# Double-buffering the rope staging: two `pre` and two `rot` buffers, rope steps moved one quarter earlier, first scores one quarter later

A Trainium2 kernel in raw Bass, reviewed for correctness before it was run.

## The reference

~~~python
import jax, jax.numpy as jnp
from jax import lax
import numpy as np
D_MODEL = 1024
BATCH = 1
SEQ = 4096
DEPTH = 1
CHUNK = 64
HEAD_DIM = 64
A_Q_HEADS = 8
A_KV_HEADS = 2
A_GROUP = A_Q_HEADS // A_KV_HEADS
A_WINDOW = 128
A_BACK_CHUNKS = A_WINDOW // CHUNK - 1
A_WIDTH = A_Q_HEADS * HEAD_DIM
A_KV_WIDTH = A_KV_HEADS * HEAD_DIM
B_HEADS = 8
B_BACK_CHUNKS = 8
B_MAX_REL = 128
B_WIDTH = B_HEADS * HEAD_DIM
N_BRANCHES = 2
ROT_DIM = HEAD_DIM // 4
ROPE_THETA = 500000.0
EPS = 1e-5
NEG_INF = -1e30
IN_SPLITS = [A_WIDTH, A_KV_WIDTH, A_KV_WIDTH, A_WIDTH,
             B_WIDTH, B_WIDTH, B_WIDTH, B_WIDTH,
             D_MODEL, D_MODEL]
IN_TOTAL = int(sum(IN_SPLITS))
kernel_name = "hybrid_swa_sink_chunked_relpos_block"
def rms_norm(x, g):
    xf = x.astype(jnp.float32)
    y = xf * lax.rsqrt(jnp.mean(xf * xf, axis=-1, keepdims=True) + EPS)
    return (y * g.astype(jnp.float32)).astype(x.dtype)
def partial_rope(t, pos):
    half = ROT_DIM // 2
    inv_freq = jnp.power(jnp.float32(ROPE_THETA),
                         -jnp.arange(0, ROT_DIM, 2, dtype=jnp.float32) / ROT_DIM)
    ang = pos.astype(jnp.float32)[:, None] * inv_freq[None, :]
    cos = jnp.cos(ang)[None, :, None, :]
    sin = jnp.sin(ang)[None, :, None, :]
    tf = t.astype(jnp.float32)
    x1, x2, rest = tf[..., :half], tf[..., half:ROT_DIM], tf[..., ROT_DIM:]
    out = jnp.concatenate([x1 * cos - x2 * sin, x2 * cos + x1 * sin, rest], axis=-1)
    return out.astype(t.dtype)
def to_chunks(t):
    b, s = t.shape[0], t.shape[1]
    return t.reshape(b, s // CHUNK, CHUNK, *t.shape[2:])
def key_band(t, n_back):
    tc = to_chunks(t)
    nc = tc.shape[1]
    tp = jnp.pad(tc, ((0, 0), (n_back, 0), (0, 0), (0, 0), (0, 0)))
    band = jnp.stack([tp[:, j:j + nc] for j in range(n_back + 1)], axis=2)
    return band.reshape(tc.shape[0], nc, (n_back + 1) * CHUNK, *tc.shape[3:])
def band_valid(nc, n_back):
    offs = jnp.repeat(jnp.arange(n_back + 1) - n_back, CHUNK)
    return (jnp.arange(nc)[:, None] + offs[None, :]) >= 0
def swa_sink_attention(q, k, v, sinks):
    b, s = q.shape[0], q.shape[1]
    nc = s // CHUNK
    qc = to_chunks(q).reshape(b, nc, CHUNK, A_KV_HEADS, A_GROUP, HEAD_DIM)
    kb = key_band(k, A_BACK_CHUNKS)
    vb = key_band(v, A_BACK_CHUNKS)
    logits = jnp.einsum('bnqhgd,bnkhd->bnhgqk', qc, kb).astype(jnp.float32)
    logits = logits * (HEAD_DIM ** -0.5)
    valid = band_valid(nc, A_BACK_CHUNKS)
    logits = jnp.where(valid[None, :, None, None, None, :], logits, NEG_INF)
    sk = sinks.astype(jnp.float32).reshape(A_KV_HEADS, A_GROUP)[None, None, :, :, None, None]
    m = jnp.maximum(jnp.max(logits, axis=-1, keepdims=True), sk)
    p = jnp.exp(logits - m)
    probs = p / (jnp.sum(p, axis=-1, keepdims=True) + jnp.exp(sk - m))
    o = jnp.einsum('bnhgqk,bnkhd->bnqhgd', probs.astype(v.dtype), vb)
    return o.reshape(b, s, A_WIDTH)
def chunked_relpos_attention(q, k, v, rel_bias):
    b, s = q.shape[0], q.shape[1]
    nc = s // CHUNK
    band_len = (B_BACK_CHUNKS + 1) * CHUNK
    qc = to_chunks(q)
    kb = key_band(k, B_BACK_CHUNKS)
    vb = key_band(v, B_BACK_CHUNKS)
    logits = jnp.einsum('bnqhd,bnkhd->bnhqk', qc, kb).astype(jnp.float32)
    logits = logits * (HEAD_DIM ** -0.5)
    dist = B_BACK_CHUNKS * CHUNK + jnp.arange(CHUNK)[:, None] - jnp.arange(band_len)[None, :]
    idx = jnp.clip(dist, -B_MAX_REL, B_MAX_REL) + B_MAX_REL
    bias = rel_bias.astype(jnp.float32)[:, idx]
    logits = logits + bias[None, None]
    valid = band_valid(nc, B_BACK_CHUNKS)
    logits = jnp.where(valid[None, :, None, None, :], logits, NEG_INF)
    probs = jax.nn.softmax(logits, axis=-1)
    o = jnp.einsum('bnhqk,bnkhd->bnqhd', probs.astype(v.dtype), vb)
    return o.reshape(b, s, B_WIDTH)
def setup_inputs(seed: int = 0) -> dict:
    key = jax.random.key(seed)
    ks = jax.random.split(key, 12)
    f32 = jnp.float32
    x = jax.random.normal(ks[0], (BATCH, SEQ, D_MODEL), f32)
    norm_g = 1.0 + 0.02 * jax.random.normal(ks[1], (DEPTH, D_MODEL), f32)
    w_in = jax.random.normal(ks[2], (DEPTH, D_MODEL, IN_TOTAL), f32) * D_MODEL ** -0.5
    a_sinks = 0.5 * jax.random.normal(ks[3], (DEPTH, A_Q_HEADS), f32)
    b_rel_bias = 0.1 * jax.random.normal(ks[4], (DEPTH, B_HEADS, 2 * B_MAX_REL + 1), f32)
    w_br_a = jax.random.normal(ks[5], (DEPTH, A_WIDTH, D_MODEL), f32) * A_WIDTH ** -0.5
    w_br_b = jax.random.normal(ks[6], (DEPTH, B_WIDTH, D_MODEL), f32) * B_WIDTH ** -0.5
    gate_bias = 0.02 * jax.random.normal(ks[7], (DEPTH, N_BRANCHES, D_MODEL), f32)
    w_out = jax.random.normal(ks[8], (DEPTH, D_MODEL, D_MODEL), f32) * D_MODEL ** -0.5
    final_g = 1.0 + 0.02 * jax.random.normal(ks[9], (D_MODEL,), f32)
    return {"x": x, "norm_g": norm_g, "w_in": w_in, "a_sinks": a_sinks,
            "b_rel_bias": b_rel_bias, "w_br_a": w_br_a, "w_br_b": w_br_b,
            "gate_bias": gate_bias, "w_out": w_out, "final_g": final_g}
def reference(x, norm_g, w_in, a_sinks, b_rel_bias, w_br_a, w_br_b, gate_bias, w_out, final_g):
    b, s, _ = x.shape
    pos = jnp.arange(s)
    split_pts = list(np.cumsum(IN_SPLITS)[:-1])
    for layer in range(DEPTH):
        h = rms_norm(x, norm_g[layer])
        proj = jnp.einsum('bsd,de->bse', h, w_in[layer])
        (qa, ka, va, za, qb, kb, vb, zb, ga, gb) = jnp.split(proj, split_pts, axis=-1)
        qa = partial_rope(qa.reshape(b, s, A_Q_HEADS, HEAD_DIM), pos)
        ka = partial_rope(ka.reshape(b, s, A_KV_HEADS, HEAD_DIM), pos)
        va = va.reshape(b, s, A_KV_HEADS, HEAD_DIM)
        ya = swa_sink_attention(qa, ka, va, a_sinks[layer]) * jax.nn.silu(za)
        qb = qb.reshape(b, s, B_HEADS, HEAD_DIM)
        kb = kb.reshape(b, s, B_HEADS, HEAD_DIM)
        vb = vb.reshape(b, s, B_HEADS, HEAD_DIM)
        yb = chunked_relpos_attention(qb, kb, vb, b_rel_bias[layer]) * jax.nn.silu(zb)
        ya = jnp.einsum('bsw,wd->bsd', ya, w_br_a[layer])
        yb = jnp.einsum('bsw,wd->bsd', yb, w_br_b[layer])
        merged = (jax.nn.sigmoid(ga + gate_bias[layer, 0]) * ya
                  + jax.nn.sigmoid(gb + gate_bias[layer, 1]) * yb)
        x = x + jnp.einsum('bsd,de->bse', merged, w_out[layer])
    return rms_norm(x, final_g)
_drawn_inputs = setup_inputs
def setup_inputs(seed=0):
    import zlib
    import numpy as np
    out = dict(_drawn_inputs(seed))
    spreads = {}
    factors = {'norm_g': 8.0, 'a_sinks': 8.0, 'b_rel_bias': 8.0, 'gate_bias': 8.0, 'final_g': 2.85}
    for name, (base, spread) in spreads.items():
        noise = np.random.default_rng([zlib.crc32(name.encode()), seed]).standard_normal(out[name].shape)
        drawn = base * np.exp(spread * noise) if base else spread * noise
        out[name] = __import__('jax').numpy.asarray(drawn.astype(out[name].dtype))
    for name, factor in factors.items():
        out[name] = (out[name] * factor).astype(out[name].dtype)
    return out
~~~

## The kernel before

This version passed the check below.

Parts that the change does not touch are left out, as marked.

~~~python
import concourse.bass as bass
from concourse import mybir
import numpy as np
FP32 = mybir.dt.float32
FP32R = mybir.dt.float32r
BF16 = mybir.dt.bfloat16
ALU = mybir.AluOpType
ACT = mybir.ActivationFunctionType
AX = mybir.AxisListType
P = 128
D = 1024
KT = D // P
SEQ = 4096
BLK = 512
TT = BLK // P
NBLK = SEQ // BLK
HD = 64
HALF_ROT = HD // 8
PAIRS = 4
SETS = 2 * PAIRS
CHUNK = 64
A_KEYS = 2 * P
B_KEYS = 5 * P
B_HALF = B_KEYS // 2
BACK = B_KEYS // P - 1
NEG = -1e30
EPS = 1e-5
SCALE = HD ** -0.5
ORDER = [0, 4, 1, 5, 2, 6, 3, 7]
POS = {s: n for n, s in enumerate(ORDER)}
A_TURNS = [[(0, 0), (1, 0)], [(0, 1), (1, 1)], [(0, 2), (1, 2)], [(0, 3), (1, 3), (0, -1), (1, -1)]]
B_TURNS = [[(0, -1)], [(1, -1)], [(0, 0)], [(1, 0)], [(0, -2)], [(1, -2)], [(0, 1)], [(1, 1)],
           [(0, -3), (1, -3)], [(0, 2), (1, 2)], [(0, -4), (1, -4), (0, 3), (1, 3)]]
A_BURSTS = [[0], [1], [2], [3, -1]]
B_BURSTS = [[-1], [0], [-2], [1], [-3], [2], [-4, 3]]
A_OUT = (0, 1, 1, 0)
B_OUT = (0, 1, 0, 1, 0, 0, 1, 0, 0, 1, 0)
RING = 4
# ... lines 39 to 56 left out
def weight_tiles():
    names = "k0 q0 v0 k4 q4 z0 q1 z4 k5 q5 z1 q2 z5 k6 q6 z2 q3 z6 k7 q7 z3 z7"
    tiles = [("vt", kk) for kk in range(O_TILES)] + [(t[0], int(t[1])) for t in names.split()]
    for d in range(AHEAD):
        tiles += [("ga", d), ("gb", d)]
# ... lines 62 to 66 left out
AHEAD = 3
HALVES = 2
O_TILES = KT // HALVES
V_BANK = 1
SQUARED_AT = (4, 5, 8, 10)
SPREAD_AT = 12
BROADCAST_AT = 17
NORMED_AT = 18
TILES = weight_tiles()
NW = len(TILES)
assert NW % 2 == 0 and len(set(TILES)) == NW
O_BANKED = 2
A_BEATS = "T0 F G T1 V0 F H D T2 V1 S0 F E0 T3 V2 F S1 V3 F E1 F F S2 F E2 F F S3 F E3 F"
B_BEATS = "F T0 F G T1 F H D T2 V0 F T3 F T4 V1 S0 F T5 E0 F T6 V2 S1 F T7 E1 F T8 V3 S2 F T9 E2 V4 S3 T10 F E3 V5 F V6"
BEATS_QUARTERS = 12
NORM_AFTER = 4
EARLY = 1
ROW_PARTS = 4
SPLIT_AT = (3, 1)
KEPT = range(PAIRS - 1, SETS)
QUARTERS = 4
def block_plan():
    plan = []
    def tile(name, n):
        i = TILES.index((name, n))
        return [[("mm", i, c)] for c in range(QUARTERS - 1)] + [[("mm", i, QUARTERS - 1), ("job", name, n)]]
    def tiles(first, last):
        return [g for t in TILES[TILES.index(first):TILES.index(last) + 1] for g in tile(*t)]
    q, v, k4 = tile("q", 0), tile("v", 0), tile("k", 4)
    lead = [[("mm", n, c)] for n in range(O_TILES) for c in range(QUARTERS)]
    lead[0] = [("claim_v",), *lead[0]]
    lead[-1] = [*lead[-1], ("v_out",)]
    lead += [*tile("k", 0), q[0], [*q[1], ("rope_in_k", 0)], q[2], [("rope_k", 0), *q[3]],
             v[0], [*v[1], ("rope_in", 0)], v[2], [("rope", 0), *v[3]], [("turn_v", 0), *k4[0]], *k4[1:], *tile("q", 4)]
    for t in range(TT):
        at_ = QUARTERS * O_TILES + 15 + t
        lead[at_] = [("scores", 0, t), *lead[at_], ("exps", 0, t)]
        lead[2 * t + 1] = [*lead[2 * t + 1], ("square", t)]
        lead[2 * t + 7] = [*lead[2 * t + 7], ("finish", t)]
        lead[2 * t + 11] = [*lead[2 * t + 11], ("store", t)]
    for steps in lead:
        plan += steps
    fill = tiles(("z", 0), ("gb", AHEAD - 1))
    first_fill = TILES.index(("z", 0))
    for i in range(first_fill, TILES.index(("gb", AHEAD - 1)) + 1):
        name, s = TILES[i]
        at_ = QUARTERS * (i - first_fill + 1)
        if name == "q" and s < PAIRS:
            fill[at_] = [*fill[at_], ("rope_in", s)]
            fill[at_ + 3] = [("rope", s), *fill[at_ + 3]]
    fill += [[("mm", TILES.index(("br", 0)), 0)], [("mm", TILES.index(("br", 0)), 1), ("job", "ya", 0)]]
    for n, s in enumerate(ORDER):
        nxt = ORDER[n + 1] if n + 1 < SETS else None
        quarters = 0
        for beat in (A_BEATS if s < PAIRS else B_BEATS).split():
            kind, no = beat[0], int(beat[1:] or 0)
            if kind == "F":
                quarters += 1
                steps = fill.pop(0) if fill else []
                plan += steps
                open_ = any(x[0] == "mm" and (x[2] in (1, 2) or TILES[x[1]][0] == "br") for x in steps)
                if quarters >= NORM_AFTER and open_ and ("norm", s) not in plan:
                    plan.append(("norm", s))
            elif kind == "T":
                plan.append(("turn_p", s, no))
            elif kind == "V":
                plan.append(("values", s, no))
            elif kind == "S" and nxt is not None:
                plan.append(("scores", nxt, no))
            elif kind == "E" and nxt is not None:
                plan.append(("exps", nxt, no))
                if no == TT - 1 and nxt in KEPT:
                    plan.append(("keep_k", nxt))
            elif kind == "D":
# ... lines 141 to 150 left out
    plan += [("gate", ORDER[-1]), ("gate_rest", ORDER[-1])]
    early = tile("ga", AHEAD)[:EARLY]
    for steps in early:
        plan += steps
# ... lines 155 to 200 left out
PLAN = block_plan()
def check_plan():
    assert [step[1] for step in PLAN if step[:1] == ("mm",) and step[2] == 0] == list(range(NW))
USES_ACC = ("job", "turn_v", "norm")
# ... lines 205 to 207 left out
BRANCH = (("job", "ya"), ("job", "yb"))
JOB = numbered([s for s in PLAN if s[:2] not in BRANCH], USES_ACC)
NJOB = len(JOB)
# ... lines 211 to 233 left out
WHERE, ON_BANK = accumulators()
ROPE_NO = numbered(PLAN, ("rope_k", "rope"))
NROPE = PAIRS + 1
KEEP_NO = numbered(PLAN, ("keep_k", "keep_v"))
NKEEP = len(KEEP_NO)
NUNIT = 2 * SETS * TT
NTILE = SETS * TT
# ... lines 241 to 249 left out
FIRST_TURN, FIRST_ON = turn_table(True)
TURN, TURN_ON = turn_table(False)
# ... lines 252 to 255 left out
def check_ring():
    for first, table in ((True, FIRST_TURN), (False, TURN)):
        done, at_ = {}, {}
        for i, step in enumerate(PLAN):
            if step[0] == "values":
                for turn in turns_for(step[1], step[2], first):
                    done[turn] = i
            elif step[0] == "turn_p":
                at_[step[1:]] = i
        order = list(table)
        for k, turn in enumerate(order):
            assert k < RING or done[order[k - RING]] < at_[turn], (first, turn)
check_ring()
def program(nc, x, x_t, w, near, far, sinks, norm_g, final_g, gate_b, rope_tab, eye, out):
    off = [(nc.sbuf_base + 63) // 64 * 64]
    def at(name, shape, dt, offset):
        return nc.alloc_sbuf_tensor_at(name, shape, dt, offset=offset)
    def sb(name, shape, dt=FP32):
        size = int(np.prod(shape[1:])) * (2 if dt == BF16 else 4)
        here = off[0]
        off[0] += (size + 63) // 64 * 64
        return at(name, shape, dt, here)
    h_hi = sb("h_hi", [P, KT, BLK], FP32R)
    h_lo = sb("h_lo", [P, KT, BLK], FP32R)
# ... lines 280 to 290 left out
    z = [z0, sb("z1", [P, BLK])]
    junk = at("junk", [P, D], BF16, z1_at)
    y_at = off[0]
    y_hi = sb("y_hi", [P, SETS, BLK], FP32R)
    y_lo = sb("y_lo", [P, SETS, BLK], FP32R)
    rows = at("rows", [P, TT, D], FP32, y_at)
    xt = at("xt", [P, KT, BLK], FP32, y_at + 4 * KT * BLK)
    m_at = off[0]
    m_hi = sb("m_hi", [P, KT, BLK], FP32R)
    m_lo = sb("m_lo", [P, KT, BLK], FP32R)
    probs_b = [at(f"probs_b{i}", [P, TT, B_KEYS], FP32, m_at + 4 * TT * B_KEYS * i) for i in range(2)]
    pt_at = m_at + 8 * TT * B_KEYS
    probs_t = [at(f"probs_t{i}", [P, BLK], FP32, pt_at + 4 * BLK * i) for i in range(RING)]
    pa_at = pt_at + 4 * BLK * RING
    assert pa_at + 4 * TT * A_KEYS <= off[0]
    y_lo_at = y_at + 4 * SETS * BLK
    pre = at("pre", [P, BLK], FP32, y_lo_at + 4 * BLK * 3)
    bias = sb("bias", [P, 9, A_KEYS])
    x_in0_at = off[0]
    x_in = [sb("x_in0", [P, D]), at("x_in1", [P, D], FP32, q_at)]
    probs_a = [at("probs_a0", [P, TT, A_KEYS], FP32, pa_at), at("probs_a1", [P, TT, A_KEYS], FP32, x_in0_at)]
    g_in = sb("g_in", [P, KT])
    g_out = sb("g_out", [P, D])
    cs = sb("cs", [P, 2, BLK])
    th = sb("th", [P, 2 * AHEAD, BLK])
    gate = sb("gate", [P, BLK])
    part_at = off[0]
    part = sb("part", [P, BLK])
    turned = at("turned", [P, BLK], FP32, part_at)
    whole_at = off[0]
    whole = sb("whole", [P, BLK])
    spread = at("spread", [P, TT, P], FP32, whole_at)
    ident = sb("ident", [P, P])
    rot = sb("rot", [P, BLK])
    far_sb = sb("far_sb", [P, 8])
    sink_sb = sb("sink_sb", [P, 8])
    gb_raw = sb("gb_raw", [P, 2 * KT])
    gb_half = sb("gb_half", [P, 2 * KT])
    sums = sb("sums", [P, 2, 2 * TT])
    negm = sb("negm", [P, 2, 2 * TT])
    mx = sb("mx", [P, 2])
    esink = sb("esink", [P, 2 * TT])
    den = sb("den", [P, 2 * TT])
    rden = sb("rden", [P, 2 * TT])
    ssq = sb("ssq", [P, 2, TT])
    var = sb("var", [P, 2, TT])
    rstd = sb("rstd", [P, 2, TT])
    mhalf = sb("mhalf", [P, TT])
    assert off[0] <= nc.sbuf_usable_end, (off[0], nc.sbuf_usable_end)
    acc = [nc.alloc_psum_tensor(f"acc{i}", [P, BLK], FP32) for i in range(2)]
    sc = [nc.alloc_psum_tensor(f"sc{i}", [P, 2, BLK], FP32) for i in range(2)]
    ps_pt = nc.alloc_psum_tensor("ps_pt", [P, BLK], FP32)
    ps_o = nc.alloc_psum_tensor("ps_o", [P, BLK], FP32)
# ... lines 344 to 364 left out
    xt_in = [sem(f"xt_in{i}") for i in range(2)]
    h_done = sem("h_done")
    o_used = sem("o_used")
    v_used = sem("v_used")
    v_out = [sem("v_out_act"), sem("v_out_dve")]
    o_full = sem("o_full")
    rows_added = sem("rows_added")
    scores_full = sem("scores_full")
    scores_shaped = sem("scores_shaped")
    max_ready = sem("max_ready")
    neg_ready = sem("neg_ready")
    probs_ready = sem("probs_ready")
    pt_full = sem("pt_full")
    pt_out = [sem("pt_out_act"), sem("pt_out_dve")]
    pair_valued = sem("pair_valued")
    rope_swapped = sem("rope_swapped")
    rope_cos = sem("rope_cos")
    rope_sin = sem("rope_sin")
    rope_done = sem("rope_done")
    cs_in = sem("cs_in")
    z_tanh = sem("z_tanh")
    sink_exp = sem("sink_exp")
    den_ready = sem("den_ready")
    rden_ready = sem("rden_ready")
    rows_ready = sem("rows_ready")
    y_whole = sem("y_whole")
    y_hi_done = sem("y_hi_done")
    y_done = sem("y_done")
    m_whole = sem("m_whole")
    m_hi_done = sem("m_hi_done")
    m_done = sem("m_done")
    kept = sem("kept")
    x_came = [sem(f"x_came{i}") for i in range(2)]
    x_ssq = sem("x_ssq")
# ... lines 399 to 408 left out
    pool_waited = sem("pool_waited")
    zeroed = sem("zeroed")
    c_dve = sem("c_dve")
    N_CONSTS = 5
    ADDED = HALVES * TT - O_BANKED
# ... lines 414 to 419 left out
    def split_at(step):
        half = SPLIT_AT.index(step[2])
        return step[1] + 2 - half, half
    def wait_full(eng, b, step):
# ... lines 424 to 450 left out
    NEARLY = sum(early_half(n) for n in range(NW))
    def wait_tile_used(eng, b, n, half):
# ... lines 453 to 459 left out
        elif name == "vt":
            eng.wait_ge(v_used, b * O_TILES + (idx + 1))
        elif name == "o":
            part_, kk = divmod(idx, O_TILES)
            if kk == O_TILES - 1:
                eng.wait_ge(o_full, b * (HALVES * TT) + TT * (part_ + 1))
            else:
                eng.wait_ge(o_used, b * (KT - HALVES) + (part_ * (O_TILES - 1) + kk + 1))
        else:
            wait_full(eng, b, ("job", name, idx))
# ... lines 470 to 494 left out
    with blk as block:
        @block.sync
        def _(sp):
            def load_w(b, n):
                if n >= NW:
                    b, n = b + 1, n - NW
                g = b * NW + n
                if not (isinstance(b, int) and g < 2):
                    sp.wait_ge(w_split, 2 * g - 2)
                sp.dma_start(w_raw[n % 2][:, :], w[n]).then_inc(w_in[n % 2], 16)
            def load_x(b, t):
                sp.dma_start(x_in[t % 2][:, :], x[bass.ds(b * BLK + t * P, P), :]).then_inc(x_came[t % 2], 16)
            def load_xt(b, i):
                sp.dma_start(xt[:, xt_part(i), :],
                             x_t[bass.ds(b, 1), :, xt_part(i), :].rearrange("a p k t -> (a p) k t")).then_inc(xt_in[i], 16)
            def load_rows(b, part_):
                c = slice(part_ * (D // ROW_PARTS), (part_ + 1) * (D // ROW_PARTS))
                sp.dma_start(rows[:, :, c],
                             x[bass.ds(b * BLK, BLK), c].rearrange("(t p) d -> p t d", p=P)).then_inc(rows_in[part_], 16)
            def swap(b, step):
                wait_freed(sp, b, step)
                for h0 in (0, HD):
                    for to, src in ((h0, h0 + HALF_ROT), (h0 + HALF_ROT, h0)):
                        sp.dma_start(rot[to:to + HALF_ROT, :], pre[src:src + HALF_ROT, :]).then_inc(rope_swapped, 16)
            def store(b, t):
                sp.wait_ge(o_done, b * TT + (t + 1))
                sp.dma_start(out[bass.ds(b * BLK + t * P, P), :], rows[:, t, :]).then_inc(out_sent, 16)
            for t in range(TT):
                sp.dma_start(rows[:, t, :], x[t * P:(t + 1) * P, :]).then_inc(first_x_in[t], 16)
            sp.dma_start(g_in[:, :], norm_g).then_inc(norm_in, 16)
            sp.dma_start(ident[:, :], eye).then_inc(ident_in, 16)
            load_w(0, 0)
            for i in range(2):
                sp.dma_start(xt[:, xt_part(i), :], x_t[0][:, xt_part(i), :]).then_inc(xt_in[i], 16)
            load_w(0, 1)
            for dst, src in ((g_out[:, :], final_g), (bias[:, 0:8, :], near), (far_sb[:, :], far),
                             (sink_sb[:, :], sinks), (gb_raw[:, :], gate_b)):
                sp.dma_start(dst, src).then_inc(consts_in, 16)
            sp.dma_start(cs[:, :, :], rope_tab[0]).then_inc(cs_in, 16)
            sp.wait_ge(zeroed, 6)
            def body(b, first, last):
                for step in PLAN:
# ... lines 537 to 540 left out
                    elif step == ("scores", ORDER[-1], 0) and not last:
                        sp.wait_ge(rope_done, (b + 1) * NROPE)
                        sp.dma_start(cs[:, :, :], rope_tab[bass.ds(b + 1, 1)].rearrange("a p c t -> (a p) c t")).then_inc(cs_in, 16)
                    elif step[0] == "fetch_x" and not last:
                        t = step[1]
                        if t == 0:
                            sp.wait_ge(y_full, b * (2 * KT) + 2 * KT)
                        elif t >= 2:
                            sp.wait_ge(x_ssq, (b + 1) * TT + (t - 1))
                        load_x(b + 1, t)
                    elif step[0] == "fetch_xt" and not last:
                        load_xt(b + 1, step[1])
                    elif step[0] == "fetch_rows":
                        if step[1] == 0:
                            sp.wait_ge(y_full, b * (2 * KT) + 2 * KT)
                        load_rows(b, step[1])
                    elif step[0] == "store" and not first:
                        store(b - 1, step[1])
            blocks(sp, body)
            for t in range(TT):
                store(NBLK - 1, t)
            sp.wait_ge(out_sent, 16 * TT * NBLK)
        @block.gpsimd
        def _(pool):
            def hold(semaphore, count):
                pool.wait_ge(semaphore, count)
                pool.sem_inc(pool_waited, 1)
            pool.memset(mhalf[:, :], -0.5).then_inc(zeroed, 1)
            pool.memset(k_a[:, 0:P], 0.0).then_inc(zeroed, 1)
            pool.memset(v_a[:, 0, :], 0.0).then_inc(zeroed, 1)
            pool.memset(k_b[:, :, 0:BLK], 0.0).then_inc(zeroed, 1)
            pool.memset(v_b[:, 0:TT, :], 0.0).then_inc(zeroed, 1)
            pool.memset(rot[:, :], 0.0).then_inc(zeroed, 1)
            pool.wait_ge(zeroed, 6)
            def rsqrt(which, t, n, got, got_count, mid, done, count):
                hold(got, got_count)
                pool.tensor_scalar(var[:, which, t:t + n], ssq[:, which, t:t + n], 1.0 / D, EPS,
                                   ALU.mult, ALU.add).then_inc(mid, 1)
                hold(mid, count)
                pool.tensor_tensor(rstd[:, which, t:t + n], var[:, which, t:t + n], mhalf[:, 0:n],
                                   ALU.pow).then_inc(done, 1)
            def rsqrt_x(b):
                rsqrt(0, 0, TT, x_ssq, (b + 1) * TT, x_var, x_rstd, b + 1)
            def rsqrt_row(b, t):
                rsqrt(1, t, 1, o_ssq, b * TT + (t + 1), o_var, o_rstd, b * TT + (t + 1))
            def split_lo(b, n, half):
                if n >= NW:
                    b, n = b + 1, n - NW
                c = half_tile(half)
                pool.wait_ge(w_hi_done, b * (2 * NW) + (2 * n + half + 1))
                pool.tensor_tensor(w_lo[n % 2][:, c], w_raw[n % 2][:, c], w_hi[n % 2][:, c].bitcast(FP32),
                                   ALU.subtract).then_inc(w_split, 1)
            def roped(step):
                return k_a[:, P:P + BLK] if step[0].endswith("_k") else q[POS[step[1]] % 2][:, :]
            rsqrt_x(0)
            for half in range(3):
                split_lo(0, half // 2, half % 2)
            def body(b, first, last):
                for step in PLAN:
                    if step[0] == "mm" and step[2] in SPLIT_AT:
                        n, half = split_at(step)
                        if not (last and n >= NW):
                            split_lo(b, n, half)
                    elif step[0] == "keep_k" and not last:
                        s = step[1]
                        hold(scores_full, tile_no(b, s, TT - 1) + 1)
                        if s < PAIRS:
                            pool.tensor_copy(k_a[:, 0:P], k_a[:, BLK:BLK + P]).then_inc(kept, 1)
                        else:
                            pool.tensor_copy(k_b[:, s - PAIRS, 0:BLK], k_b[:, s - PAIRS, BLK:2 * BLK]).then_inc(kept, 1)
                    elif step[0] == "keep_v" and not last:
                        s = step[1]
                        hold(pair_valued, b * SETS + (POS[s] + 1))
                        if s < PAIRS:
                            pool.tensor_copy(v_a[:, 0, :], v_a[:, TT, :]).then_inc(kept, 1)
                        else:
                            c = (s - PAIRS) * P
                            pool.tensor_copy(v_b[:, 0:TT, c:c + P], v_b[:, TT:2 * TT, c:c + P]).then_inc(kept, 1)
                    elif step[0] in ("rope_in", "rope_in_k"):
                        job_ = ("job", "k" if step[0] == "rope_in_k" else "q", step[1])
                        bank_, k = WHERE[job_]
                        hold(acc_free[bank_], b * ON_BANK[bank_] + (k + 1))
                        if step[0] == "rope_in_k" and not first:
                            hold(kept, (b - 1) * NKEEP + (KEEP_NO[("keep_k", PAIRS - 1)] + 1))
                        pool.wait_ge(cs_in, 16 * (b + 1))
                        pool.tensor_tensor(roped(step), pre[:, :], cs[:, 0, :], ALU.mult).then_inc(rope_cos, 1)
                    elif step[0] in ("rope", "rope_k"):
                        no = ROPE_NO[step]
                        hold(rope_cos, b * NROPE + (no + 1))
                        pool.wait_ge(rope_swapped, b * (64 * NROPE) + 64 * (no + 1))
                        pool.tensor_tensor(rot[:, :], rot[:, :], cs[:, 1, :], ALU.mult).then_inc(rope_sin, 1)
                        pool.wait_ge(rope_sin, b * NROPE + (no + 1))
                        pool.tensor_tensor(roped(step), roped(step), rot[:, :], ALU.add).then_inc(rope_done, 1)
                    elif step[0] == "next_rstd" and not last:
                        rsqrt_x(b + 1)
                    elif step[0] == "finish" and not first:
                        rsqrt_row(b - 1, step[1])
            blocks(pool, body)
            for t in range(TT):
                rsqrt_row(NBLK - 1, t)
        @block.tensor
        def _(pe):
            pe.wait_ge(ident_in, 16)
            def claim(b, step):
                bank_, k = WHERE[step]
                if not (isinstance(b, int) and b == 0 and k == 0):
                    pe.wait_ge(acc_free[bank_], b * ON_BANK[bank_] + k)
            def wait_both(b, *jobs):
# ... lines 649 to 663 left out
            turn_rstd(0)
            pe.wait_ge(zeroed, 6)
            def token_products(b, n, c):
                half, kk = divmod(TILES[n][1], O_TILES)
                closing = kk == O_TILES - 1
                if c % 2 == 0:
                    pe.wait_ge(w_split, b * (2 * NW) + (2 * n + (2 if closing else c // 2 + 1)))
# ... lines 671 to 694 left out
            def value_columns(b, first, n, c):
                kk = TILES[n][1]
                if c % 2 == 0:
                    pe.wait_ge(w_split, b * (2 * NW) + (2 * n + c // 2 + 1))
                    pe.wait_ge(h_done, b * KT + (2 * kk + c // 2 + 1))
                if n == 0 and c == 0 and not first:
                    pe.wait_ge(rows_added, (b - 1) * ADDED + TT)
# ... lines 702 to 746 left out
            def scores(b, first, s, t):
# ... lines 748 to 759 left out
                if t == 0:
                    if a_branch:
                        pe.wait_ge(rope_done, b * NROPE + (s + 2))
                        if not first:
                            wait_kept(pe, b, "keep_k", PAIRS - 1)
# ... lines 765 to 802 left out
            def values(b, first, s, v):
# ... lines 804 to 807 left out
                if js[0] == every[0]:
                    if s < PAIRS:
                        wait_freed(pe, b, ("turn_v", 0))
                    else:
                        for engine in range(2):
# ... lines 813 to 831 left out
                if js[-1] == every[-1]:
                    mm.then_inc(pair_valued, 1)
            def turn_four(b, step, src):
                for c in range(4):
                    mm = pe.transpose(bank(step)[:, c * P:(c + 1) * P], src[:, c * P:(c + 1) * P], ident[:, :])
# ... lines 837 to 861 left out
        def _(act):
            def split_hi(b, n, half):
# ... lines 864 to 867 left out
                if not (isinstance(b, int) and b == 0 and n < 2):
                    wait_tile_used(act, b, n - 2, half)
                act.activation(w_hi[n % 2][:, c], w_raw[n % 2][:, c], ACT.Copy).then_inc(w_hi_done, 1)
            def square_x(b, t):
                if isinstance(b, int) and b == 0:
# ... lines 873 to 886 left out
            def h_part(b, k):
                act.wait_ge(x_normed, b * KT + (k + 1))
                act.activation(h_hi[:, k, :], xt[:, k, :], ACT.Copy).then_inc(h_hi_done, 1)
            for t in range(TT):
                square_x(0, t)
            for half in range(2):
                split_hi(0, 0, half)
            for k in range(KT):
                h_part(0, k)
            split_hi(0, 1, 0)
            def job_done(b, first, step):
                name, idx = step[1:]
                ps = bank(step)[:, :]
                wait_full(act, b, step)
                if name in ("k", "q") and idx < PAIRS:
                    no = ROPE_NO[("rope_k" if name == "k" else "rope", idx)]
                    if not (first and no == 0):
                        act.wait_ge(rope_done, b * NROPE + no)
                    act.activation(pre[:, :], ps, ACT.Copy,
                                   scale=SCALE if name == "q" else 1.0).then_inc(free(step), 1)
                elif name == "k":
                    if not first:
                        wait_kept(act, b, "keep_k", idx)
                    act.activation(k_b[:, idx - PAIRS, BLK:2 * BLK], ps, ACT.Copy).then_inc(free(step), 1)
                elif name == "q":
                    act.activation(q[POS[idx] % 2][:, :], ps, ACT.Copy, scale=SCALE).then_inc(free(step), 1)
                elif name == "v":
                    act.activation(turned[:, :], ps, ACT.Copy).then_inc(free(step), 1)
                elif name == "z":
                    act.activation(th[:, 0, :], ps, ACT.Tanh, scale=0.5).then_inc(z_tanh, 1)
                elif name in ("ga", "gb"):
                    i = ("ga", "gb").index(name)
                    if name == "ga" and idx == 0:
                        wait_freed(act, b, ("job", "z", ORDER[-1]))
                    act.activation(th[:, 2 * (idx % AHEAD) + i, :], ps, ACT.Tanh, scale=0.5,
                                   bias=gb_half[:, i * KT + idx:i * KT + idx + 1]).then_inc(free(step), 1)
            def body(b, first, last):
                for step in PLAN:
# ... lines 925 to 929 left out
                    elif kind == "v_out":
                        act.wait_ge(v_used, (b + 1) * O_TILES)
                        if not first:
                            wait_kept(act, b, "keep_v", SETS - 1)
                        for t in (0, 2):
                            act.activation(v_b[:, TT + t, :], ps_v[t], ACT.Copy).then_inc(v_out[0], 1)
                    elif kind == "merge_hi":
                        d = step[1]
                        act.wait_ge(m_whole, b * KT + (d + 1))
                        act.activation(m_hi[:, d, :], whole[:, :], ACT.Copy, scale=0.5).then_inc(m_hi_done, 1)
                    elif kind == "job" and step[1] not in ("ya", "yb"):
                        job_done(b, first, step)
# ... lines 942 to 951 left out
                    elif kind == "turn_p":
                        turn, parts = step[1:], segments(*step[1:], first)
                        if parts and TURN[turn][1] == 0:
                            n = sum(part_[3] for part_ in parts) * P
                            act.wait_ge(pt_full, turned_by(b, turn))
                            act.activation(ring(first, turn)[:, 0:n], ps_pt[:, 0:n], ACT.Copy).then_inc(pt_out[0], 1)
                    elif kind == "sink" and step[1] < PAIRS:
                        s = step[1]
# ... lines 960 to 965 left out
                    elif kind == "gate":
                        s = step[1]
                        act.wait_ge(y_whole, b * SETS + (POS[s] + 1))
                        if s == ORDER[0] and not first:
                            act.wait_ge(out_sent, b * (16 * TT))
                        act.activation(y_hi[:, s, :], whole[:, :], ACT.Copy).then_inc(y_hi_done, 1)
                    elif kind == "next_square" and not last:
                        square_x(b + 1, step[1])
# ... lines 974 to 981 left out
        def _(dve):
            def spread_rstd(b):
# ... lines 984 to 986 left out
                dve.tensor_scalar(spread[:, :, :], rstd[:, 0, :].unsqueeze(2).to_broadcast([P, TT, P]), 1.0, None,
                                  ALU.mult).then_inc(x_spread, 1)
            def norm_x(b, k):
                if k == 0:
# ... lines 991 to 993 left out
                dve.scalar_tensor_tensor(out=xt[:, k, :], in0=xt[:, k, :], scalar=g_in[:, k:k + 1],
                                         in1=ps_rstd[:, :], op0=ALU.mult, op1=ALU.mult).then_inc(x_normed, 1)
            def h_rest(b, k):
                dve.wait_ge(h_hi_done, b * KT + (k + 1))
                dve.tensor_tensor(h_lo[:, k, :], xt[:, k, :], h_hi[:, k, :].bitcast(FP32),
                                  ALU.subtract).then_inc(h_done, 1)
            def next_h(b, k):
                norm_x(b, k)
# ... lines 1002 to 1005 left out
            def finish(b, t):
                dve.wait_ge(o_rstd, b * TT + (t + 1))
                dve.scalar_tensor_tensor(out=rows[:, t, :], in0=rows[:, t, :], scalar=rstd[:, 1, t:t + 1],
                                         in1=g_out[:, :], op0=ALU.mult, op1=ALU.mult).then_inc(o_done, 1)
            spread_rstd(0)
            dve.wait_ge(norm_in, 16)
            for k in range(KT):
                next_h(0, k)
            dve.wait_ge(consts_in, 16 * N_CONSTS)
            dve.tensor_scalar(gb_half[:, :], gb_raw[:, :], 0.5, None, ALU.mult).then_inc(c_dve, 1)
            for h in range(8):
                dve.tensor_scalar(bias[:, h, :], bias[:, h, :], far_sb[:, h:h + 1], None,
# ... lines 1018 to 1023 left out
            def shape_scores(b, first, s, t, hh):
# ... lines 1025 to 1031 left out
                else:
# ... lines 1033 to 1041 left out
                    tab, dst = bias[:, head_no(s, hh), c:A_KEYS], s_[:, 1, near0 + c:B_HALF]
                dve.tensor_tensor(dst, dst, tab, ALU.add).then_inc(scores_shaped, 1)
            def row_max(b, s, t, hh):
                n, c = POS[s], 2 * t + hh
# ... lines 1046 to 1053 left out
                dve.tensor_scalar(nm, mx[:, hh:hh + 1], sink_sb[:, head:head + 1], -1.0,
                                  ALU.max, ALU.mult).then_inc(neg_ready, 1)
            def job_done(b, first, step):
                name, idx = step[1:]
                if name == "z":
# ... lines 1059 to 1064 left out
                    dve.scalar_tensor_tensor(out=z[n % 2][:, :], in0=th[:, 0, :], scalar=1.0,
                                             in1=bank(step)[:, :],
                                             op0=ALU.add, op1=ALU.mult).then_inc(free(step), 1)
                elif name in ("ya", "yb"):
                    i = ("ya", "yb").index(name)
# ... lines 1070 to 1072 left out
                    dve.scalar_tensor_tensor(out=dst[:, :], in0=th[:, 2 * (idx % AHEAD) + i, :], scalar=1.0,
                                             in1=ps_y[i],
                                             op0=ALU.add, op1=ALU.mult).then_inc((ya_read, yb_read)[i], 1)
                    if i:
                        dve.wait_ge(ya_read, b * KT + (idx + 1))
                        dve.wait_ge(yb_read, b * KT + (idx + 1))
                        dve.tensor_tensor(whole[:, :], part[:, :], gate[:, :], ALU.add).then_inc(m_whole, 1)
            def body(b, first, last):
                for step in PLAN:
# ... lines 1082 to 1100 left out
                    elif kind == "v_out":
                        dve.wait_ge(v_used, (b + 1) * O_TILES)
                        if not first:
                            wait_kept(dve, b, "keep_v", SETS - 1)
                        dve.tensor_copy(v_b[:, TT + 3, :], ps_v[3]).then_inc(free(("claim_v",)), 1)
                        dve.tensor_copy(v_b[:, TT + 1, :], ps_v[1]).then_inc(v_out[1], 1)
                    elif kind == "denominators":
# ... lines 1108 to 1111 left out
                        if s < PAIRS:
                            dve.wait_ge(sink_exp, b * (2 * PAIRS) + (2 * s + 2))
                            dve.tensor_tensor(den[:, :], total, esink[:, :], ALU.add).then_inc(den_ready, 1)
                            dve.wait_ge(den_ready, b * PAIRS + (s + 1))
                            total = den[:, :]
                        dve.reciprocal(rden[:, :], total).then_inc(rden_ready, 1)
                        dve.wait_ge(rden_ready, b * SETS + (n + 1))
                        dve.tensor_scalar(part[:, :].rearrange("p (n c) -> p n c", c=HD),
                                          rden[:, :].unsqueeze(2).to_broadcast([P, 2 * TT, HD]), 0.5, None,
                                          ALU.mult).then_inc(rows_ready, 1)
                    elif kind == "norm":
                        s = step[1]
                        wait_full(dve, b, step)
                        dve.tensor_tensor(gate[:, :], bank(step)[:, :], z[POS[s] % 2][:, :],
                                          ALU.mult).then_inc(free(step), 1)
                    elif kind == "gate":
                        s = step[1]
                        dve.wait_ge(pair_valued, b * SETS + (POS[s] + 1))
                        wait_freed(dve, b, ("norm", s))
                        dve.tensor_tensor(whole[:, :], ps_o[:, :], gate[:, :], ALU.mult).then_inc(y_whole, 1)
                    elif kind == "merge_rest":
                        d = step[1]
                        dve.wait_ge(m_hi_done, b * KT + (d + 1))
                        dve.scalar_tensor_tensor(out=m_lo[:, d, :], in0=whole[:, :], scalar=0.5,
                                                 in1=m_hi[:, d, :].bitcast(FP32),
                                                 op0=ALU.mult, op1=ALU.subtract).then_inc(m_done, 1)
                    elif kind == "gate_rest":
                        s = step[1]
# ... lines 1140 to 1142 left out
                    elif kind == "add_rows":
# ... lines 1144 to 1150 left out
                        dve.tensor_tensor(dst, ps_tok[half][t], dst,
                                          ALU.add).then_inc(free(("claim_o", t)) if banked else rows_added, 1)
                    elif kind == "next_rstd" and not last:
                        spread_rstd(b + 1)
# ... lines 1155 to 1175 left out
def kernel(x, norm_g, w_in, a_sinks, b_rel_bias, w_br_a, w_br_b, gate_bias, w_out, final_g):
# ... lines 1177 to 1223 left out
    args = {n: nc.dram_tensor(n, a.shape, mybir.dt.from_np(a.dtype), kind="ExternalInput").ap()
            for n, a in arrays.items()}
    args["out"] = nc.dram_tensor("out", (SEQ, D), FP32, kind="ExternalOutput").ap()
# ... lines 1227 to 1230 left out
~~~

## The change

The rotary step for the first key tile and the first query tile shared one `pre` and one `rot` buffer, so ScalarE could not evacuate `q 0` until the rope of `k 0` had finished. The change gives each rope number a buffer by parity. The second pair lies in `y_lo` slots 6 and 7, which are idle after `h` has been formed, and `rot[1]` is zeroed there once per block. ScalarE now waits only for the rope two numbers back. The rope steps move one quarter earlier in the plan, and the first scores one quarter later.

~~~diff
--- before.py
+++ after.py
@@ -95,12 +95,12 @@
     q, v, k4 = tile("q", 0), tile("v", 0), tile("k", 4)
     lead = [[("mm", n, c)] for n in range(O_TILES) for c in range(QUARTERS)]
     lead[0] = [("claim_v",), *lead[0]]
     lead[-1] = [*lead[-1], ("v_out",)]
-    lead += [*tile("k", 0), q[0], [*q[1], ("rope_in_k", 0)], q[2], [("rope_k", 0), *q[3]],
-             v[0], [*v[1], ("rope_in", 0)], v[2], [("rope", 0), *v[3]], [("turn_v", 0), *k4[0]], *k4[1:], *tile("q", 4)]
+    lead += [*tile("k", 0), [*q[0], ("rope_in_k", 0)], q[1], [("rope_k", 0), *q[2]], q[3],
+             [*v[0], ("rope_in", 0)], v[1], [("rope", 0), *v[2]], v[3], [("turn_v", 0), *k4[0]], *k4[1:], *tile("q", 4)]
     for t in range(TT):
-        at_ = QUARTERS * O_TILES + 15 + t
+        at_ = QUARTERS * O_TILES + 16 + t
         lead[at_] = [("scores", 0, t), *lead[at_], ("exps", 0, t)]
         lead[2 * t + 1] = [*lead[2 * t + 1], ("square", t)]
         lead[2 * t + 7] = [*lead[2 * t + 7], ("finish", t)]
         lead[2 * t + 11] = [*lead[2 * t + 11], ("store", t)]
@@ -303,9 +303,9 @@
     probs_t = [at(f"probs_t{i}", [P, BLK], FP32, pt_at + 4 * BLK * i) for i in range(RING)]
     pa_at = pt_at + 4 * BLK * RING
     assert pa_at + 4 * TT * A_KEYS <= off[0]
     y_lo_at = y_at + 4 * SETS * BLK
-    pre = at("pre", [P, BLK], FP32, y_lo_at + 4 * BLK * 3)
+    pre = [at(f"pre{i}", [P, BLK], FP32, y_lo_at + 4 * BLK * n) for i, n in enumerate((3, 6))]
     bias = sb("bias", [P, 9, A_KEYS])
     x_in0_at = off[0]
     x_in = [sb("x_in0", [P, D]), at("x_in1", [P, D], FP32, q_at)]
     probs_a = [at("probs_a0", [P, TT, A_KEYS], FP32, pa_at), at("probs_a1", [P, TT, A_KEYS], FP32, x_in0_at)]
@@ -320,9 +320,9 @@
     whole_at = off[0]
     whole = sb("whole", [P, BLK])
     spread = at("spread", [P, TT, P], FP32, whole_at)
     ident = sb("ident", [P, P])
-    rot = sb("rot", [P, BLK])
+    rot = [sb("rot0", [P, BLK]), at("rot1", [P, BLK], FP32, y_lo_at + 4 * BLK * 7)]
     far_sb = sb("far_sb", [P, 8])
     sink_sb = sb("sink_sb", [P, 8])
     gb_raw = sb("gb_raw", [P, 2 * KT])
     gb_half = sb("gb_half", [P, 2 * KT])
@@ -379,8 +379,9 @@
     pair_valued = sem("pair_valued")
     rope_swapped = sem("rope_swapped")
     rope_cos = sem("rope_cos")
     rope_sin = sem("rope_sin")
+    rot_zeroed = sem("rot_zeroed")
     rope_done = sem("rope_done")
     cs_in = sem("cs_in")
     z_tanh = sem("z_tanh")
     sink_exp = sem("sink_exp")
@@ -511,12 +512,15 @@
                 c = slice(part_ * (D // ROW_PARTS), (part_ + 1) * (D // ROW_PARTS))
                 sp.dma_start(rows[:, :, c],
                              x[bass.ds(b * BLK, BLK), c].rearrange("(t p) d -> p t d", p=P)).then_inc(rows_in[part_], 16)
             def swap(b, step):
+                i = ROPE_NO[("rope_k" if step[1] == "k" else "rope", step[2])] % 2
+                if i:
+                    sp.wait_ge(rot_zeroed, b + 1)
                 wait_freed(sp, b, step)
                 for h0 in (0, HD):
                     for to, src in ((h0, h0 + HALF_ROT), (h0 + HALF_ROT, h0)):
-                        sp.dma_start(rot[to:to + HALF_ROT, :], pre[src:src + HALF_ROT, :]).then_inc(rope_swapped, 16)
+                        sp.dma_start(rot[i][to:to + HALF_ROT, :], pre[i][src:src + HALF_ROT, :]).then_inc(rope_swapped, 16)
             def store(b, t):
                 sp.wait_ge(o_done, b * TT + (t + 1))
                 sp.dma_start(out[bass.ds(b * BLK + t * P, P), :], rows[:, t, :]).then_inc(out_sent, 16)
             for t in range(TT):
@@ -569,9 +573,9 @@
             pool.memset(k_a[:, 0:P], 0.0).then_inc(zeroed, 1)
             pool.memset(v_a[:, 0, :], 0.0).then_inc(zeroed, 1)
             pool.memset(k_b[:, :, 0:BLK], 0.0).then_inc(zeroed, 1)
             pool.memset(v_b[:, 0:TT, :], 0.0).then_inc(zeroed, 1)
-            pool.memset(rot[:, :], 0.0).then_inc(zeroed, 1)
+            pool.memset(rot[0][:, :], 0.0).then_inc(zeroed, 1)
             pool.wait_ge(zeroed, 6)
             def rsqrt(which, t, n, got, got_count, mid, done, count):
                 hold(got, got_count)
                 pool.tensor_scalar(var[:, which, t:t + n], ssq[:, which, t:t + n], 1.0 / D, EPS,
@@ -600,8 +604,11 @@
                     if step[0] == "mm" and step[2] in SPLIT_AT:
                         n, half = split_at(step)
                         if not (last and n >= NW):
                             split_lo(b, n, half)
+                    if step == ("mm", TILES.index(("k", 0)), 0):
+                        hold(h_done, (b + 1) * KT)
+                        pool.memset(rot[1][:, :], 0.0).then_inc(rot_zeroed, 1)
                     elif step[0] == "keep_k" and not last:
                         s = step[1]
                         hold(scores_full, tile_no(b, s, TT - 1) + 1)
                         if s < PAIRS:
@@ -622,16 +629,17 @@
                         hold(acc_free[bank_], b * ON_BANK[bank_] + (k + 1))
                         if step[0] == "rope_in_k" and not first:
                             hold(kept, (b - 1) * NKEEP + (KEEP_NO[("keep_k", PAIRS - 1)] + 1))
                         pool.wait_ge(cs_in, 16 * (b + 1))
-                        pool.tensor_tensor(roped(step), pre[:, :], cs[:, 0, :], ALU.mult).then_inc(rope_cos, 1)
+                        no = ROPE_NO[(step[0].replace("_in", ""), step[1])]
+                        pool.tensor_tensor(roped(step), pre[no % 2][:, :], cs[:, 0, :], ALU.mult).then_inc(rope_cos, 1)
                     elif step[0] in ("rope", "rope_k"):
                         no = ROPE_NO[step]
                         hold(rope_cos, b * NROPE + (no + 1))
                         pool.wait_ge(rope_swapped, b * (64 * NROPE) + 64 * (no + 1))
-                        pool.tensor_tensor(rot[:, :], rot[:, :], cs[:, 1, :], ALU.mult).then_inc(rope_sin, 1)
+                        pool.tensor_tensor(rot[no % 2][:, :], rot[no % 2][:, :], cs[:, 1, :], ALU.mult).then_inc(rope_sin, 1)
                         pool.wait_ge(rope_sin, b * NROPE + (no + 1))
-                        pool.tensor_tensor(roped(step), roped(step), rot[:, :], ALU.add).then_inc(rope_done, 1)
+                        pool.tensor_tensor(roped(step), roped(step), rot[no % 2][:, :], ALU.add).then_inc(rope_done, 1)
                     elif step[0] == "next_rstd" and not last:
                         rsqrt_x(b + 1)
                     elif step[0] == "finish" and not first:
                         rsqrt_row(b - 1, step[1])
@@ -899,11 +907,11 @@
                 ps = bank(step)[:, :]
                 wait_full(act, b, step)
                 if name in ("k", "q") and idx < PAIRS:
                     no = ROPE_NO[("rope_k" if name == "k" else "rope", idx)]
-                    if not (first and no == 0):
-                        act.wait_ge(rope_done, b * NROPE + no)
-                    act.activation(pre[:, :], ps, ACT.Copy,
+                    if not (first and no < 2):
+                        act.wait_ge(rope_done, b * NROPE + no - 1)
+                    act.activation(pre[no % 2][:, :], ps, ACT.Copy,
                                    scale=SCALE if name == "q" else 1.0).then_inc(free(step), 1)
                 elif name == "k":
                     if not first:
                         wait_kept(act, b, "keep_k", idx)
~~~

## The check

The check is the build for the chip, then a run in the instruction-level simulator with its race detector on. The run must end, and the outputs must be finite and agree with the reference within bounds. The ways it can end:

A. it passes
B. a data race: two accesses to the same memory (SBUF, PSUM or DRAM) that nothing orders, a PSUM bank conflict among them
C. a semaphore race: a wait that different increments can meet, or an increment or clear that is not ordered with a wait and can change what the wait sees
D. deadlock or hang: instructions wait on each other for ever, whether the build finds the cycle, the simulator stops, or the run times out
E. NaN or inf turns up in an output or on the way
F. wrong values: finite, but they differ from the reference by more than the check allows
G. a read of memory that was never written or still holds another tile's data, or an access out of bounds
H. the build refuses the kernel: no space, an operand or instruction that the hardware rules do not allow, or a check of the builder such as low-precision accumulation
I. the chip stops the program with an error

## The review, before the run

**Placement of the new buffers.** `y_lo` and `xt` share bytes, so `pre[1]` is `xt[6]`/`y_lo[6]` and `rot[1]` is `xt[7]`/`y_lo[7]`.
- The memset follows `hold(h_done, (b + 1) * KT)`, so every read of `xt` for this block is over.
- ScalarE's write of `pre[1]` follows `wait_full` on `q 0`. PE reaches that job only after the `vt` tiles, whose waits cover all eight `h_done` counts.
- The last odd rope is number 3 (`q 2`). `scores(2)` waits for `rope_done >= 5b+4`, and `gate_rest` of sets 6 and 7 comes units later, behind `pair_valued`. The `y_lo` writes are safe.
- `xt` for the next block is loaded after `y_full`. Safe.

**Rope numbers and buffer reuse.** The numbers are k0=0, q0=1, q1=2, q2=3, q3=4, so `no % 2` gives 0,1,0,1,0.
- Numbers 2, 3 and 4 wait for `rope_done` of 5b+1, 5b+2 and 5b+3, which is the previous owner of the same parity.
- Number 0 of a later block waits only for 5b-1, although number 4 of the previous block also used index 0. `scores(3)` on PE had already waited for 5b, and SP waits for `(b + 1) * NROPE` before reloading `cs`. Closed transitively.
- `rot` rows outside the swap stay zero after the sine product, as before.

**`rot_zeroed`.** There is one increment per block, and the SP wait is `b + 1`. The next memset follows the next block's `h_done`, which follows SP's own `xt` load. Safe. `zeroed` still reaches 6.

**Plan and deadlock.** `lead` has 36 entries and the last index used is 32+3=35. Job order is unchanged. When Pool stops at `rope_in_k`, `q 0` is fully split and `v 0` half split, so PE can finish `k 0` and `q 0`. SP meets the `k 0` swap before Pool needs it. No cycle found.

**SBUF and build.** `rot0` takes the old space and the other new tensors alias `y_lo`. One semaphore is added. The new `if`/`elif` split on Pool is harmless, because an `mm` step matches no later arm.

**`rope_swapped`: least trust.** Each swap issues four DMAs of 16, all on this one semaphore. Pool waits with `pool.wait_ge(rope_swapped, b * (64 * NROPE) + 64 * (no + 1))`, which is 64 for `k 0` in block 0.

Before the change, ScalarE's copy for `q 0` waited for `rope_done` 1. The second swap was therefore issued only after Pool had passed its wait for 64. Now the copy is guarded by `if not (first and no < 2)`: no wait in block 0, and only 5b in later blocks.

The other paths into SP's second swap do not restore the order:
- `rot_zeroed` is raised at the first `k 0` quarter, before `rope_k`.
- `wait_freed` needs ScalarE, which needs PE to finish `q 0`. PE needs `w_split` 12, which Pool reaches at `("mm", 4, 1)`, also before `rope_k`.
- `load_w` waits on `w_split`. The SP steps that call it are hidden, but with tiles 0 and 1 preloaded, the likely call there is tile 7, needing 12 as well.
- SP never waits on `rope_swapped`.

Eight DMAs can therefore be outstanding on the semaphore, up to 128 counts. Any 64 of them meet Pool's wait, including some from the swap into `rot[1]` while part of `rot[0]` is still landing. The Trainium skill's "DMA: Bandwidth & Descriptors" warns of exactly this: two DMAs in flight on one semaphore can fill each other's count, and the same queue does not order their completion.

A tile of matmuls probably takes longer than a swap, so values would likely be right. The order is still unproven. Elsewhere the kernel separates such streams (`w_in[n % 2]`, `xt_in[i]`, `rows_in[part_]`), but `rope_swapped` was not split by parity.

Later swaps are ordered: `scores(0)`, `scores(1)` and `scores(2)` each wait for the preceding rope before PE reaches `q 1`, `q 2` and `q 3`.

**Numerics.** Arithmetic is unchanged.

Chances: A 0.22, B 0.08, C 0.62, D 0.03, E 0.01, F 0.02, G 0.01, H 0.01, I 0.00.

Forecast: C

## The result

The version failed with a semaphore race.

~~~text
SemaphoreRace: SP (I-150) increments semaphore 138:rope_swapped from 64 to 80 and is not ordered after Pool (I-1144)'s wait for it >= 64, which can be met by SP (I-142) (incremented it to 16), SP (I-143) (incremented it to 32), SP (I-144) (incremented it to 48), SP (I-145) (incremented it to 64) and also by SP (I-143) (incremented it to 32), SP (I-144) (incremented it to 48), SP (I-145) (incremented it to 64) and this update: on hardware the wait may pass after either.
~~~

## The repair

A later version passed the same check. Against the failing version:

~~~diff
--- before.py
+++ after.py
@@ -371,19 +371,19 @@
     rows_added = sem("rows_added")
     scores_full = sem("scores_full")
     scores_shaped = sem("scores_shaped")
     max_ready = sem("max_ready")
     neg_ready = sem("neg_ready")
     probs_ready = sem("probs_ready")
     pt_full = sem("pt_full")
     pt_out = [sem("pt_out_act"), sem("pt_out_dve")]
     pair_valued = sem("pair_valued")
-    rope_swapped = sem("rope_swapped")
+    rope_swapped = [sem(f"rope_swapped{i}") for i in range(2)]
     rope_cos = sem("rope_cos")
     rope_sin = sem("rope_sin")
     rot_zeroed = sem("rot_zeroed")
     rope_done = sem("rope_done")
     cs_in = sem("cs_in")
     z_tanh = sem("z_tanh")
     sink_exp = sem("sink_exp")
     den_ready = sem("den_ready")
     rden_ready = sem("rden_ready")
@@ -508,24 +508,22 @@
             def load_xt(b, i):
                 sp.dma_start(xt[:, xt_part(i), :],
                              x_t[bass.ds(b, 1), :, xt_part(i), :].rearrange("a p k t -> (a p) k t")).then_inc(xt_in[i], 16)
             def load_rows(b, part_):
                 c = slice(part_ * (D // ROW_PARTS), (part_ + 1) * (D // ROW_PARTS))
                 sp.dma_start(rows[:, :, c],
                              x[bass.ds(b * BLK, BLK), c].rearrange("(t p) d -> p t d", p=P)).then_inc(rows_in[part_], 16)
             def swap(b, step):
                 i = ROPE_NO[("rope_k" if step[1] == "k" else "rope", step[2])] % 2
-                if i:
-                    sp.wait_ge(rot_zeroed, b + 1)
                 wait_freed(sp, b, step)
                 for h0 in (0, HD):
                     for to, src in ((h0, h0 + HALF_ROT), (h0 + HALF_ROT, h0)):
-                        sp.dma_start(rot[i][to:to + HALF_ROT, :], pre[i][src:src + HALF_ROT, :]).then_inc(rope_swapped, 16)
+                        sp.dma_start(rot[i][to:to + HALF_ROT, :], pre[i][src:src + HALF_ROT, :]).then_inc(rope_swapped[i], 16)
             def store(b, t):
                 sp.wait_ge(o_done, b * TT + (t + 1))
                 sp.dma_start(out[bass.ds(b * BLK + t * P, P), :], rows[:, t, :]).then_inc(out_sent, 16)
             for t in range(TT):
                 sp.dma_start(rows[:, t, :], x[t * P:(t + 1) * P, :]).then_inc(first_x_in[t], 16)
             sp.dma_start(g_in[:, :], norm_g).then_inc(norm_in, 16)
             sp.dma_start(ident[:, :], eye).then_inc(ident_in, 16)
             load_w(0, 0)
             for i in range(2):
@@ -629,19 +627,19 @@
                         hold(acc_free[bank_], b * ON_BANK[bank_] + (k + 1))
                         if step[0] == "rope_in_k" and not first:
                             hold(kept, (b - 1) * NKEEP + (KEEP_NO[("keep_k", PAIRS - 1)] + 1))
                         pool.wait_ge(cs_in, 16 * (b + 1))
                         no = ROPE_NO[(step[0].replace("_in", ""), step[1])]
                         pool.tensor_tensor(roped(step), pre[no % 2][:, :], cs[:, 0, :], ALU.mult).then_inc(rope_cos, 1)
                     elif step[0] in ("rope", "rope_k"):
                         no = ROPE_NO[step]
                         hold(rope_cos, b * NROPE + (no + 1))
-                        pool.wait_ge(rope_swapped, b * (64 * NROPE) + 64 * (no + 1))
+                        pool.wait_ge(rope_swapped[no % 2], b * (64 * (3 - no % 2)) + 64 * (no // 2 + 1))
                         pool.tensor_tensor(rot[no % 2][:, :], rot[no % 2][:, :], cs[:, 1, :], ALU.mult).then_inc(rope_sin, 1)
                         pool.wait_ge(rope_sin, b * NROPE + (no + 1))
                         pool.tensor_tensor(roped(step), roped(step), rot[no % 2][:, :], ALU.add).then_inc(rope_done, 1)
                     elif step[0] == "next_rstd" and not last:
                         rsqrt_x(b + 1)
                     elif step[0] == "finish" and not first:
                         rsqrt_row(b - 1, step[1])
             blocks(pool, body)
             for t in range(TT):
@@ -902,20 +900,22 @@
             for k in range(KT):
                 h_part(0, k)
             split_hi(0, 1, 0)
             def job_done(b, first, step):
                 name, idx = step[1:]
                 ps = bank(step)[:, :]
                 wait_full(act, b, step)
                 if name in ("k", "q") and idx < PAIRS:
                     no = ROPE_NO[("rope_k" if name == "k" else "rope", idx)]
-                    if not (first and no < 2):
-                        act.wait_ge(rope_done, b * NROPE + no - 1)
+                    if not first or no >= 2:
+                        act.wait_ge(rope_done, b * NROPE + max(no - 1, 0))
+                    if no == 1:
+                        act.wait_ge(rot_zeroed, b + 1)
                     act.activation(pre[no % 2][:, :], ps, ACT.Copy,
                                    scale=SCALE if name == "q" else 1.0).then_inc(free(step), 1)
                 elif name == "k":
                     if not first:
                         wait_kept(act, b, "keep_k", idx)
                     act.activation(k_b[:, idx - PAIRS, BLK:2 * BLK], ps, ACT.Copy).then_inc(free(step), 1)
                 elif name == "q":
                     act.activation(q[POS[idx] % 2][:, :], ps, ACT.Copy, scale=SCALE).then_inc(free(step), 1)
                 elif name == "v":
~~~

## Which parts matter

Each of these was run through the same check:

- only the part of the repair at lines 517 to 518 (from `if i:`) of the failing version: failed with a semaphore race, as before
- only the part of the repair at lines 911 to 912 (from `if not (first and no < 2):`) of the failing version: failed with a semaphore race, as before
- the repair without its part at lines 517 to 518 (from `if i:`) of the failing version: passed the check
- the repair without its part at lines 911 to 912 (from `if not (first and no < 2):`) of the failing version: passed the check

## Why

The fault is that two swaps can be in flight on one semaphore. It comes from two facts together.

**Shared semaphore.** Every swap issues four DMAs, each ending in `.then_inc(rope_swapped, 16)`, so one swap is worth 64. For `k 0` in block 0, `b` and `no` are both 0. Pool's `pool.wait_ge(rope_swapped, b * (64 * NROPE) + 64 * (no + 1))` is then a wait for 64.

**Relaxed order.** Before the change, ScalarE guarded its copy for `q 0` (number 1) with `act.wait_ge(rope_done, b * NROPE + no)`, which is 1 in block 0. The swap of `q 0` needs that copy. It could therefore be issued only after rope 0 had finished, hence after Pool had passed its wait for 64. With two `pre` buffers the guard became `if not (first and no < 2):`, so that copy has no such wait in block 0. SP's other wait, `sp.wait_ge(rot_zeroed, b + 1)`, is met by a memset that Pool issues before the rope. Nothing orders the second swap after Pool's wait.

The tool message is this arithmetic. I-142 to I-145 are the four DMAs of the first swap, 16 to 64. I-150 is the first DMA of the second swap, 64 to 80. I-143, I-144, I-145 and I-150 also make 4 × 16 = 64, with I-142 still outstanding.

**The repair.** What removes the race is `rope_swapped = [sem(f"rope_swapped{i}") for i in range(2)]`, with the increment on `rope_swapped[i]` and the wait on `rope_swapped[no % 2]`. Numbers 0, 2, 4 use the even semaphore, 192 counts a block. Numbers 1, 3 use the odd one, 128 a block. This matches `64 * (3 - no % 2)` and `64 * (no // 2 + 1)`.

Within one parity the order still holds. The copies for numbers 2, 3 and 4 wait for `rope_done` of 5b+1, 5b+2 and 5b+3, which is after Pool's wait for the previous owner of that parity. From block to block, SP waits for `(b + 1) * NROPE` before it reloads `cs`. The second way of meeting the wait no longer exists, so this is a cure and not a silenced check.

**Parts with no bearing on the failure.**
- Dropping the SP wait on `rot_zeroed` did not remove the race when run alone, and the repair passes without that part.
- The ScalarE edit did not remove it when run alone, and the repair passes without it. It puts a `rot_zeroed` wait on ScalarE. It also raises number 0's wait in later blocks from 5b−1 to 5b.

The repair without the ScalarE part has no waiter on `rot_zeroed` at all and still passes. A likely reason is that Pool's `split_lo` at `("mm", 4, 1)`, which makes the second half of tile 5 (`q 0`), comes after the memset in Pool's code. PE's wait for that tile is among the lines left out.

**Not settled.** The semaphore split alone, with neither other part, was not run. The parts runs suggest it is the smallest repair. Putting back the old `rope_done` wait should also remove the race, at the cost of the overlap; not run. The shifted rope and score steps in the plan were not tested apart.

## On a chip

It can do harm if the two swaps overlap in time: Pool could multiply `rot[0]` before all its rows had landed, and `k_a` would then be wrong with no error. The Trainium skill's "DMA: Bandwidth & Descriptors" reports stale reads on trn2 from two DMAs sharing a semaphore; by its rule an SP copy over 8 partitions uses 8 engines and posts the other 8 counts at once, so the `q 0` swap could add 32 counts before any of its data lands. Whether the swaps really overlap in this kernel is a matter of timing that nothing shown measures.

## The review in hindsight

The review was right, and named the semaphore, the wait and the pair of swaps in the message. The deciding step was to ask what the removed wait had also been doing: "Before the change, ScalarE's copy for `q 0` waited for `rope_done` 1. The second swap was therefore issued only after Pool had passed its wait for 64." It then checked the other paths into SP's second swap (`rot_zeroed`, `wait_freed` and the weight loads) and found none that put SP behind Pool's wait. Its remark that later swaps are ordered is consistent with the repair, which passes with two semaphores, one per parity.

One weak spot is "A tile of matmuls probably takes longer than a swap, so values would likely be right." No time was worked out for it. The review also did not count that a copy on fewer than 16 engines posts part of its increment at once, which makes an overlap worse than a partly filled count. The forecast did not depend on this.

## What to carry to other kernels

When a buffer is doubled and the wait that protected its reuse is relaxed, list every semaphore whose counts that wait also kept apart. DMA completions can come out of order, so for a cumulative count of them on one semaphore, check that the next batch's increments are ordered after the previous consumer's wait. If two DMA batches may now be in flight together, give each buffer its own semaphore, recompute the per-trip totals for each, as here with 3 × 64 and 2 × 64, and check that successive batches on the same semaphore are still ordered.
